# A change to a kernel

A Trainium2 kernel in Tile. Each change is traced through the code before it is run; then its result is given, and at the end why.

## The inputs

From the reference program:

~~~python
D_MODEL = 1024
BATCH = 1
SEQ = 512
DEPTH = 2
GRID_W = 64
CTX_LEN = 256
N_BRANCH = 4
MIX_W = D_MODEL // 2
HEAD_DIM = 64
S5_GROUP_CH = 16
S5_GROUPS = MIX_W // S5_GROUP_CH
S5_STATE = 64
S5_DT_MIN = 1e-3
S5_DT_MAX = 1e-1
CONV_W = 3
NA_HEADS = MIX_W // HEAD_DIM
NA_ROWS = 8
NA_COLS = 16
GQA_Q_HEADS = MIX_W // HEAD_DIM
GQA_KV_HEADS = 2
GQA_KV_W = GQA_KV_HEADS * HEAD_DIM
ATTN_BLOCK = 128
WINDOW = 128
ROPE_BASE = 10000.0
ROPE_PAIRS = HEAD_DIM // 4
EPS = 1e-6
NEG_INF = -1e30
BRANCH_NAMES = ("s5", "conv", "na", "gqa")
PROJ_LAYOUT = (
    ("s5_u", MIX_W), ("s5_gate", MIX_W),
    ("conv_v", MIX_W), ("conv_b", MIX_W), ("conv_c", MIX_W), ("conv_gate", MIX_W),
    ("na_q", MIX_W), ("na_k", MIX_W), ("na_v", MIX_W), ("na_gate", MIX_W),
    ("gqa_q", MIX_W), ("gqa_k", GQA_KV_W), ("gqa_v", GQA_KV_W), ("gqa_gate", MIX_W),
    ("merge_s5", D_MODEL), ("merge_conv", D_MODEL), ("merge_na", D_MODEL), ("merge_gqa", D_MODEL),
)
~~~

The reference program's inputs, by name, type and shape:

~~~text
x: float32 [1, 512, 1024]
c: float32 [1, 1024]
ctx: float32 [1, 256, 1024]
c_ctx: float32 [1024]
norm_g: float32 [2, 1024]
w_ada: float32 [2, 1024, 3072]
b_ada: float32 [2, 3072]
w_in: float32 [2, 1024, 10496]
s5_a_re: float32 [2, 2, 32, 64]
s5_a_im: float32 [2, 2, 32, 64]
s5_log_dt: float32 [2, 2, 32]
s5_b_re: float32 [2, 2, 32, 64, 16]
s5_b_im: float32 [2, 2, 32, 64, 16]
s5_c_re: float32 [2, 2, 32, 16, 64]
s5_c_im: float32 [2, 2, 32, 16, 64]
s5_d: float32 [2, 32, 16]
s5_w_glu: float32 [2, 512, 512]
conv_w: float32 [2, 3, 512]
conv_b: float32 [2, 512]
na_q_g: float32 [2, 64]
na_k_g: float32 [2, 64]
na_rel_bias: float32 [2, 8, 15, 31]
gqa_q_g: float32 [2, 64]
gqa_k_g: float32 [2, 64]
gqa_sink: float32 [2, 8]
w_br: float32 [2, 4, 512, 1024]
w_out: float32 [2, 1024, 1024]
~~~

## The kernel

This version passes the check below. Parts that the changes do not touch are left out, as marked.

~~~python
# ... lines 1 to 5 stand in the diff
import concourse.tile as tile
from concourse import mybir
from concourse.bass_utils import run_bass_kernel_spmd
F32 = mybir.dt.float32
F32R = mybir.dt.float32r
AF = mybir.ActivationFunctionType
OP = mybir.AluOpType
PSUM = bass.MemoryType.PSUM
L = 2
D = 1024
SEQ = 512
CTX = 256
TOK = CTX + SEQ
NEG = -1e30
EPS = 1e-6
KD = D // 128
U_BR, U_OUT, U_GLU, N_UNITS = 82, 98, 106, 108
S5_U, S5_GATE, CV_V, CV_B, CV_C, CV_GATE = 0, 4, 8, 12, 16, 20
NA_Q, NA_K, NA_V, NA_GATE, GQ_Q, GQ_K, GQ_V, GQ_GATE, MERGE = 24, 28, 32, 36, 40, 44, 45, 46, 50
C_BADA, C_G, C_CONVB, C_CONVW, C_NAQ, C_NAK, C_GQQ, C_GQK, C_SINK, N_COLS = 0, 24, 32, 36, 48, 49, 50, 51, 52, 60
B_S5, B_CONV, B_NA, B_GQA = 0, 1, 2, 3
NA_KEYS = [(0, 2), (0, 3), (1, 4), (2, 4)]
Q = 8
NCH = TOK // Q
CC = CTX // Q
SG = 4
TWO_PI_4 = [1.5703125, 0.00048375129699707031, 7.5495336018e-08]
def layouts(x, c, ctx, c_ctx, norm_g, w_ada, b_ada, w_in, s5_a_re, s5_a_im, s5_log_dt,
# ... lines 34 to 37 left out
    xc = np.concatenate([ctx[0], x[0]], axis=0)
# ... lines 39 to 41 left out
    cols = np.zeros((L, 128, N_COLS), f)
# ... lines 43 to 46 left out
    for n, g in ((C_NAQ, na_q_g), (C_NAK, na_k_g), (C_GQQ, gqa_q_g), (C_GQK, gqa_k_g)):
        cols[:, :, n] = np.tile(g, (1, 2))
# ... lines 49 to 52 left out
    br = w_br.reshape(L, 4, 4, 128, 8, 128).transpose(0, 1, 4, 3, 2, 5)
    wu[:, 82:98] = br.reshape(L, 16, 2, 128, 4, 128).transpose(0, 1, 3, 2, 4, 5).reshape(L, 16, 128, 8, 128)
    wu[:, 98:106] = w_out.reshape(L, KD, 128, 8, 128).transpose(0, 3, 2, 1, 4)
    gl = s5_w_glu.reshape(L, 4, 128, 4, 128).transpose(0, 3, 2, 1, 4)
    wu[:, 106:108] = gl.reshape(L, 2, 2, 128, 4, 128).transpose(0, 1, 3, 2, 4, 5).reshape(L, 2, 128, 8, 128)
    a["wu"] = wu.reshape(L, N_UNITS, 128, D)
    sp = np.empty((L, 128, 3, 2, 32), f)
    for n, p in enumerate((s5_a_re, s5_a_im)):
        sp[:, :, n] = np.tile(p.transpose(0, 3, 1, 2), (1, 2, 1, 1))
# ... lines 62 to 73 left out
    r, cl = np.divmod(np.arange(128), 16)
    bias = np.full((L, 8, 4, 128, 384), NEG, f)
    for j, (k0, k1) in enumerate(NA_KEYS):
        qr, qc = r, j * 16 + cl
        kr = np.concatenate([r for _ in range(k0, k1)])
        kc = np.concatenate([b * 16 + cl for b in range(k0, k1)])
# ... lines 80 to 100 left out
    cos, sin = np.cos(ang).astype(f).T, np.sin(ang).astype(f).T
    k[:, 1285:1797] = np.tile(cos, (4, 1))
    k[:, 1797:2309] = np.concatenate([-sin, sin, -sin, sin], axis=0)
    a["kc"] = k
    return a
class Net:
    def __init__(self, tc, nc, ap, ctx, dbg):
        self.tc, self.nc, self.ap, self.dbg = tc, nc, ap, dbg
# ... lines 109 to 125 stand in the diff
    def t3(self, pool, name, tag=None, bufs=None, dt=F32):
        return pool.tile([128, TOK], dt, name=name, tag=tag or name, bufs=bufs)
    def unit(self, l, i):
        nc, p = self.nc, self.perm
        with self.tc.high_priority():
            raw = p.tile([128, D], F32, name="wraw", bufs=2)
            nc.sync.dma_start(raw, self.ap["wu"][l, i])
            hi = p.tile([128, D], F32R, name="whi", bufs=2)
            lo = p.tile([128, D], F32R, name="wlo", bufs=2)
            nc.scalar.copy(hi, raw)
            self.lo_eng.tensor_tensor(lo, raw, hi.bitcast(F32), op=OP.subtract)
        return hi, lo
# ... lines 138 to 141 left out
    def dense(self, w, k0, nk, xh, xl, parts):
        nc = self.nc
        out = {}
        for q in parts:
            s = slice(CTX, TOK) if q == "l" else slice(0, CTX)
            o = self.ps.tile([128, 512], F32, name="p" + q, bufs=2 if q == "l" else 1)
            out[q] = o[:, :s.stop - s.start]
            n = 0
            for k in range(nk):
                c = slice((k0 + k) * 128, (k0 + k + 1) * 128)
                for a, b in ((w[0], xh), (w[0], xl), (w[1], xh)):
                    nc.tensor.matmul(out[q], a[:, c], b[k][:, s], start=n == 0, stop=n == 3 * nk - 1)
                    n += 1
        return out
    def proj(self, l, i, parts):
        return self.dense(self.unit(l, i), 0, KD, self.hh, self.hl, parts)
    @staticmethod
    def span(parts):
        return slice(0 if "c" in parts else CTX, TOK if "l" in parts else CTX)
    @staticmethod
    def sl(q):
        return slice(CTX, TOK) if q == "l" else slice(0, CTX)
# ... lines 164 to 171 stand in the diff
            nc.sync.dma_start(cv, self.ap["cv"].rearrange("a b -> () a b").to_broadcast([128, 2, D]))
            nc.scalar.activation(sc, cv, AF.Tanh, scale=0.5)
            nc.vector.scalar_tensor_tensor(sc.rearrange("p a b -> p (a b)"), sc.rearrange("p a b -> p (a b)"), 1.0,
                                           cv.rearrange("p a b -> p (a b)"), op0=OP.add, op1=OP.mult)
            nc.vector.tensor_scalar(sc, sc, 0.5, None, op0=OP.mult)
        self.siluc = sc
    def adaln(self, l, pool, blocks, vecs):
        nc = self.nc
        if l not in self.mod:
            self.mod[l] = self.perm.tile([128, 24, 2], F32, name=f"mod{l}")
        m = self.mod[l]
        for b in blocks:
            w = pool.tile([128, D], F32, name="wada", bufs=2)
            nc.sync.dma_start(w, self.ap["wada"][l, b])
            for v in vecs:
                j = pool.tile([128, D], F32, name="wadaj", bufs=1)
                nc.vector.scalar_tensor_tensor(j, w, 1.0, self.siluc[:, v], op0=OP.mult, op1=OP.mult,
                                               accum_out=m[:, b, v:v + 1])
        s = slice(blocks[0], blocks[-1] + 1)
        badd = self.cols[:, l, C_BADA + s.start:C_BADA + s.stop]
        for v in vecs:
            nc.vector.tensor_tensor(m[:, s, v], m[:, s, v], badd, op=OP.add)
            if s.start == 8:
                nc.vector.scalar_tensor_tensor(m[:, s, v], m[:, s, v], 1.0, self.cols[:, l, C_G:C_G + 8],
                                               op0=OP.add, op1=OP.mult)
            if s.start == 16:
                nc.vector.tensor_scalar(m[:, s, v], m[:, s, v], 0.25, None, op0=OP.mult)
    def norm(self, l, pool, xs, q):
        nc = self.nc
        n = self.sl(q).stop - self.sl(q).start
        nb = n // 128
        v = 0 if q == "l" else 1
        sums = self.ps.tile([128, 512], F32, name="M")
        for k in range(KD):
            sq = pool.tile([128, 512], F32, name="nsq", bufs=2)[:, :n]
            nc.scalar.activation(sq, xs[k], AF.Square)
            if k == 0:
                keep = []
            keep.append(sq)
            for b in range(nb):
                nc.tensor.matmul(sums[:, b * 8 + k:b * 8 + k + 1], sq[:, b * 128:(b + 1) * 128], self.ones[:, 0:1],
                                 start=True, stop=True)
        t = pool.tile([128, 8], F32, name="ntiny", bufs=4)
        nc.vector.tensor_reduce(t[:, :nb], sums[:, :8 * nb].rearrange("p (b k) -> p b k", k=8),
                                axis=mybir.AxisListType.X, op=OP.add)
        nc.vector.tensor_scalar(t[:, :nb], t[:, :nb], 1.0 / D, EPS, op0=OP.mult, op1=OP.add)
        r = pool.tile([128, 8], F32, name="ntiny", bufs=4)
        nc.gpsimd.tensor_tensor(r[:, :nb], t[:, :nb], self.mhalf.to_broadcast([128, nb]), op=OP.pow)
        rb = self.ps.tile([128, 512], F32, name="T", bufs=2)
        for b in range(nb):
            nc.tensor.transpose(rb[:, b * 128:(b + 1) * 128], r[:, b:b + 1].to_broadcast([128, 128]), self.ident)
        rs = pool.tile([128, 512], F32, name="nrs", bufs=1)[:, :n]
        nc.scalar.copy(rs, rb[:, :n])
        m = self.mod[l]
        s = self.sl(q)
        for k in range(KD):
            h = pool.tile([128, 512], F32, name="nh", bufs=3)[:, :n]
            nc.gpsimd.tensor_tensor(h, xs[k], rs, op=OP.mult)
            nc.vector.tensor_scalar(h, h, m[:, 8 + k, v:v + 1], m[:, k, v:v + 1], op0=OP.mult, op1=OP.add)
            self.split(self.hh[k][:, s], self.hl[k][:, s], h)
    def new_h(self):
# ... lines 233 to 243 stand in the diff
        if scale == 1.0:
# ... lines 245 to 281 stand in the diff
            d = dst[:, self.sl(q)]
            if q == "l" and na:
                nc.scalar.copy(d.rearrange("p (b r c) -> p r b c", b=4, r=8),
                               z[q].rearrange("p (r b c) -> p r b c", r=8, b=4))
            else:
                nc.scalar.copy(d, z[q])
    def qk_unit(self, l, pool, blk, gain, parts, na, scale, stacks):
        nc = self.nc
        sp = self.span(parts)
        b0 = sp.start // 128
        nb = 6 - b0
        z = self.proj(l, blk, parts)
        raw = self.t3(pool, "qraw", tag="qt", bufs=5)
        self.evac(raw, z, parts, na)
        sq = self.t3(pool, "qsq", tag="qt", bufs=5)
        nc.gpsimd.tensor_tensor(sq[:, sp], raw[:, sp], raw[:, sp], op=OP.mult)
        sums = self.ps.tile([128, 512], F32, name="M")
        for b in range(nb):
            c = (b0 + b) * 128
            nc.tensor.matmul(sums[:, 2 * b:2 * b + 2], sq[:, c:c + 128], self.blk1, start=True, stop=True)
        t = pool.tile([128, 12], F32, name="qtiny", bufs=4)
        s2 = 1.0 / (scale * scale)
        nc.vector.tensor_scalar(t[:, :2 * nb], sums[:, :2 * nb], s2 / 64, EPS * s2, op0=OP.mult, op1=OP.add)
        r = pool.tile([128, 12], F32, name="qtiny", bufs=4)
        nc.gpsimd.tensor_tensor(r[:, :2 * nb], t[:, :2 * nb], self.mhalf.to_broadcast([128, 2 * nb]), op=OP.pow)
        rw = self.t3(pool, "qrw", tag="qt", bufs=5)
        nc.gpsimd.tensor_copy(rw[:, :nb * 128].rearrange("p (b c) -> p b c", c=64),
                              r[:, :2 * nb][:, :, None].to_broadcast([128, 2 * nb, 64]))
        n = self.t3(pool, "qn", tag="qt", bufs=5)
        g = self.cols[:, l, gain:gain + 1]
        for q in parts:
            s = self.sl(q)
            rb = self.ps.tile([128, 512], F32, name="T", bufs=2)
            for b in range(s.start // 128, s.stop // 128):
                nc.tensor.transpose(rb[:, b * 128 - s.start:b * 128 - s.start + 128],
                                    rw[:, (b - b0) * 128:(b - b0 + 1) * 128], self.ident)
            nc.vector.scalar_tensor_tensor(n[:, s], raw[:, s], g, rb[:, :s.stop - s.start], op0=OP.mult, op1=OP.mult)
        if not na:
            sw = self.t3(pool, "qsw", tag="qt", bufs=5)
            s = self.sl("l")
            for a, b in ((0, 32), (32, 0), (64, 96), (96, 64)):
                nc.sync.dma_start(sw[a:a + 32, s], n[b:b + 32, s])
            nc.gpsimd.tensor_tensor(n[:, s], n[:, s], self.cos, op=OP.mult)
            nc.gpsimd.tensor_tensor(sw[:, s], sw[:, s], self.sin, op=OP.mult)
            nc.vector.tensor_tensor(n[:, s], n[:, s], sw[:, s], op=OP.add)
        hi, lo = self.t3(pool, "qhi", bufs=1, dt=F32R), self.t3(pool, "qlo", bufs=1, dt=F32R)
        self.split(hi[:, sp], lo[:, sp], n[:, sp])
        for dst, part, src, h in stacks:
            s = (hi if src == "h" else lo)[h * 64:(h + 1) * 64, sp]
            nc.sync.dma_start(dst[part * 64:(part + 1) * 64, sp].bitcast(F32), s.bitcast(F32))
    def k_stacks(self, pool):
        kh = [self.t3(pool, f"kh{h}", bufs=1, dt=F32R) for h in range(2)]
        kl = [self.t3(pool, f"kl{h}", bufs=1, dt=F32R) for h in range(2)]
        return kh, kl, [(d[h], a, s, h) for d, s in ((kh, "h"), (kl, "l")) for h in range(2) for a in range(2)]
    def q_stacks(self, pool):
        qs = [self.t3(pool, f"qs{h}", bufs=1, dt=F32R) for h in range(2)]
        return qs, [(qs[h], a, s, h) for h in range(2) for a, s in ((0, "h"), (1, "l"))]
    def v_unit(self, l, pool, blk, na):
        nc = self.nc
        z = self.proj(l, blk, "cl")
        raw = self.t3(pool, "vraw", tag="qt", bufs=5)
        self.evac(raw, z, "cl", na)
        vh = pool.tile([128, 6, 128], F32R, name="vh", bufs=1)
# ... lines 345 to 352 stand in the diff
    def attend(self, pool, qs, kh, kl, vh, vl, vc, qtok, k0, k1, bias, sink, dst):
        nc = self.nc
        n = (k1 - k0) * 128
        S = self.ps.tile([128, 1024], F32, name="S")
        qa = qs[:, qtok:qtok + 128]
        for i, k in enumerate((kh, kl)):
            if n:
                nc.tensor.matmul(S[:, 512 - n:512], qa, k[:, CTX + k0 * 128:CTX + k1 * 128], start=i == 0, stop=i == 1)
        for i, k in enumerate((kh, kl)):
            nc.tensor.matmul(S[:, 512:768], qa, k[:, :CTX], start=i == 0, stop=i == 1)
# ... lines 363 to 365 left out
        nc.vector.tensor_tensor_reduce(s[:, a:640], S[:, 512 - n:768], bias, 1.0, -3.0e38, op0=OP.add, op1=OP.max,
# ... lines 367 to 379 left out
        nb = (k1 - k0) + 2
        for b0 in range(0, nb, 4):
            b1 = min(nb, b0 + 4)
            T = self.ps.tile([128, 512], F32, name="T", bufs=2)
            for b in range(b0, b1):
                nc.tensor.transpose(T[:, (b - b0) * 128:(b - b0 + 1) * 128], s[:, a + b * 128:a + (b + 1) * 128], self.ident)
            c = slice(b0 * 128, b1 * 128)
            self.split(ph[:, c], pl[:, c], T[:, :(b1 - b0) * 128])
        o = self.ps.tile([128, 512], F32, name="M")
        i = 0
        for b in range(nb):
# ... lines 391 to 398 stand in the diff
        part = y[h * 64:(h + 1) * 64]
        def f(o):
            if j < 0:
                nc.scalar.copy(part[:, (j + 2) * 128:(j + 3) * 128], o)
            elif na:
                nc.scalar.copy(part[:, CTX:].rearrange("p (r b c) -> p b r c", r=8, b=4)[:, j],
                               o.rearrange("p (r c) -> p r c", c=16))
# ... lines 406 to 465 stand in the diff
        n = 2 * ng
        raw = pool.tile([128, 3, 2, ng], F32, name="sraw", bufs=1)
        for d in range(2):
            nc.sync.dma_start(raw[:, :, d], self.ap["s5p"][l][:, :, d, g0:g0 + ng])
        flat = lambda i: raw[:, i].rearrange("p d g -> p (d g)")
        are, aim, ldt = flat(0), flat(1), flat(2)
        cnt = [0]
        def T(k=1, keep=None):
# ... lines 474 to 512 left out
        sq = tt(ts(aq, -1.0, 2.0, OP.mult, OP.add), q, OP.mult, out=T(keep="sq"))
        sn = tt(tt(s0, cq, OP.mult), tt(c0, sq, OP.mult), OP.add, out=T(keep="sn"))
        cs = tt(tt(c0, cq, OP.mult), tt(s0, sq, OP.mult), OP.subtract, out=T(keep="cs"))
        P = {}
# ... lines 517 to 519 left out
        tt(mag, cs, OP.mult, out=pr[:, 1])
        tt(mag, sn, OP.mult, out=pi[:, 1])
# ... lines 522 to 566 left out
        for t_ in (bi_, ai_):
            f = t_.rearrange("p a b -> p (a b)")
            V.tensor_scalar(f, f, self.sigma, None, op0=OP.mult)
        rho = mag
# ... lines 571 to 587 stand in the diff
        ng = P["ng"]
        c0 = g0 - P["g0"]
        m, gm = divmod(g0, 8)
        W = SG * NCH
        T3 = lambda: self.t3(pool, "s5", tag="s5", bufs=self.ns5)
        u = T3()
        uf = u[:, :W].rearrange("p (g c) -> p g c", g=SG)
        ub = u[:, W:].rearrange("p (g c) -> p g c", g=SG)
        for g in range(SG):
            r0 = (gm + g) * 16
            nc.sync.dma_start(uf[:, g], ud[m, r0:r0 + 16].rearrange("i (s c) -> s i c", s=Q))
        V.tensor_copy(ub[:, :, :CC], uf[:, :, :CC][:, :, ::-1])
        V.tensor_copy(ub[:, :, CC:], uf[:, :, CC:][:, :, ::-1])
        mt = pool.tile([128, 4, 2, SG, 16], F32, name="smt", bufs=1)
# ... lines 602 to 638 left out
            o = self.ps.tile([128, 512], F32, name="T", bufs=2)
# ... lines 640 to 646 left out
            o = self.ps.tile([128, 512], F32, name="T", bufs=2)
# ... lines 648 to 659 left out
        C, S = T3(), T3()
        t1 = T3()
        v4 = lambda t: t.rearrange("p (e a b) -> p e a b", e=2 * SG, a=12)
        for d in range(2):
            cs = slice(d * ng + c0, d * ng + c0 + SG)
            half = lambda t: v4(t)[:, d * SG:(d + 1) * SG]
            A = lambda t: t[:, 0:12, cs].rearrange("p a e -> p e a")[:, :, :, None].to_broadcast([128, SG, 12, 8])
# ... lines 667 to 680 left out
            o = self.ps.tile([128, 512], F32, name="T", bufs=2)
# ... lines 682 to 684 left out
        xs = T3()
# ... lines 686 to 688 left out
        G.tensor_tensor(xs, xs, S, op=OP.mult)
        V.tensor_tensor(x, x, xs, op=OP.add)
        gt = T3()
        V.tensor_tensor_scan(gt, R, x, 0.0, op0=OP.mult, op1=OP.add)
# ... lines 693 to 695 left out
        V.tensor_tensor(gt, gt, C, op=OP.mult)
        G.tensor_tensor(gs, gs, S, op=OP.mult)
# ... lines 698 to 702 left out
        V.tensor_tensor(hv[:, 1, :, :CC - 1], av[:, 1, :, :CC - 1][:, :, ::-1], bv[:, 1, :, :CC - 1][:, :, ::-1],
                        op=OP.subtract)
        V.tensor_tensor(hv[:, 1, :, CC:], av[:, 1, :, CC - 1:NCH - 1][:, :, ::-1], bv[:, 1, :, CC - 1:NCH - 1][:, :, ::-1],
                        op=OP.subtract)
        a = CC if l == L - 1 else 0
        o = self.ps.tile([128, 512], F32, name="T", bufs=2)
        for g in range(SG):
            og = o[:, g * NCH + a:(g + 1) * NCH]
            nc.tensor.matmul(og, TT[:, g], uf[:, g, a:], start=True, stop=False)
            nc.tensor.matmul(og, WO[:, 0, g, 1:9].rearrange("p k i -> p (k i)"), hv[:, 0, g, a:], start=False, stop=False)
            nc.tensor.matmul(og, WO[:, 1, g, 0:8].rearrange("p k i -> p (k i)"), hv[:, 1, g, a:], start=False, stop=True)
        yo = T3()
# ... lines 715 to 733 stand in the diff
                yv = y.rearrange("p (t c) -> p t c", t=Q)
                for g in range(8):
                    nc.sync.dma_start(yv[g * 16:(g + 1) * 16, :, a:],
                                      yd[m, :, g].rearrange("(t o) c -> o t c", o=16)[:, :, a:])
                q = self.t3(pool, "s5", tag="s5", bufs=self.ns5)
                qv = q.rearrange("p (t c) -> p t c", t=Q)
# ... lines 740 to 753 stand in the diff
        for i in range(2):
            w = self.unit(l, U_GLU + i)
# ... lines 756 to 791 stand in the diff
        sp = self.span(parts)
        ah = [self.t3(pool, f"ah{k}", dt=F32R) for k in range(KD)]
        al = [self.t3(pool, f"al{k}", dt=F32R) for k in range(KD)]
        for k in range(KD):
            self.split(ah[k][:, sp], al[k][:, sp], acc[k][:, sp])
        for m in range(8):
            x = xnew(m)
            nc.sync.dma_start(x[:, sp], xold(m)[:, sp])
            z = self.dense(self.unit(l, U_OUT + m), 0, KD, ah, al, parts)
            for q in parts:
                nc.vector.scalar_tensor_tensor(x[:, self.sl(q)], z[q], self.mod[l][:, 16 + m, (0 if q == "l" else 1):(1 if q == "l" else 2)],
                                               x[:, self.sl(q)], op0=OP.mult, op1=OP.add)
def body(tc, nc, ap, dbg=()):
    with ExitStack() as ctx:
        net = Net(tc, nc, ap, ctx, dbg)
# ... lines 807 to 839 stand in the diff
                if l < L - 1:
                    for m in range(8):
                        nc.sync.dma_start(xd[m], xn[m])
                        net.dump(f"x{l}{m}", xn[m])
                    with tc.tile_pool(name=f"nm_{l}", bufs=1) as p:
                        for q in "cl":
                            net.norm(l + 1, p, [x[:, net.sl(q)] for x in xn], q)
                else:
                    for m in range(8):
                        nc.sync.dma_start(ap["out"][m], xn[m][:, CTX:])
# ... lines 850 to 866 left out
~~~

## The check

Each version is built for the chip and then run in the instruction-level simulator with its race detector on. The run must end, and the outputs must be finite and agree with the reference within bounds. A version can fail by a data race, a semaphore race, a deadlock, NaN or inf, wrong values, a read of memory that it has not written, or a refusal by the build. The simulator fills memory that was never written with NaN and refuses most reads of bytes that still belong to an earlier tile. Tile gives a tile its slot at its first write; tiles of one tag take their slots in the order in which the code first writes them, while other ready work may be reordered; a deadlock over slots is found when the kernel is built.

## Change 1, to the kernel above

~~~diff
--- before.py
+++ after.py
@@ -1,5 +1,5 @@
 import math
-from contextlib import ExitStack
+from contextlib import ExitStack, nullcontext
 import numpy as np
 import concourse.bacc as bacc
 import concourse.bass as bass
@@ -109,17 +109,19 @@
         pool = lambda name, **k: ctx.enter_context(tc.tile_pool(name=name, bufs=1, **k))
         self.perm = pool("perm")
         self.ps = pool("ps", space=PSUM)
-        nc_ = self.perm.tile([128, 2309], F32, name="kc")
-        nc.sync.dma_start(nc_, ap["kc"])
-        k = nc_
+        k = self.perm.tile([128, 133], F32, name="kc")
+        nc.sync.dma_start(k, ap["kc"][:, :133])
         self.sigma, self.mhalf, self.econst = k[:, 0:1], k[:, 1:2], k[:, 2:3]
         self.blk1, self.ident = k[:, 3:5], k[:, 5:133]
-        self.gmask, self.gmask3, self.zeros = k[:, 133:773], k[:, 773:1285], k[:, 901:1157]
-        self.cos, self.sin = k[:, 1285:1797], k[:, 1797:2309]
         self.cols = self.perm.tile([128, L, N_COLS], F32, name="cols")
         nc.sync.dma_start(self.cols, ap["cols"].rearrange("l p n -> p l n"))
         self.mod = {}
         self.gd = {}
+    def attention_constants(self, pool):
+        k = pool.tile([128, 2176], F32, name="kb")
+        self.nc.sync.dma_start(k, self.ap["kc"][:, 133:])
+        self.gmask, self.gmask3, self.zeros = k[:, 0:640], k[:, 640:1152], k[:, 768:1024]
+        self.cos, self.sin = k[:, 1152:1664], k[:, 1664:2176]
     def dump(self, name, t):
         if name in self.dbg:
             self.nc.sync.dma_start(self.ap[name], t)
@@ -164,8 +166,8 @@
     def split(self, hi, lo, src, e=None):
         self.nc.scalar.copy(hi, src)
         (e or self.nc.vector).tensor_tensor(lo, src, hi.bitcast(F32), op=OP.subtract)
-    def silu_c(self):
-        nc, p = self.nc, self.perm
+    def silu_c(self, p):
+        nc = self.nc
         sc = p.tile([128, 2, D], F32, name="siluc")
         with self.tc.tile_pool(name="sc", bufs=1) as q:
             cv = q.tile([128, 2, D], F32, name="cvb")
@@ -233,11 +235,12 @@
         p = self.perm
         self.hh = [self.t3(p, f"hh{k}", dt=F32R) for k in range(KD)]
         self.hl = [self.t3(p, f"hl{k}", dt=F32R) for k in range(KD)]
-    def gate(self, l, i, br, m, y, parts, scale=1.0, order="r"):
-        nc, p = self.nc, self.perm
+    def gate(self, l, pool, i, br, m, y, parts, scale=1.0, tags=(("gt", 2), ("ghi", 1), ("glo", 1))):
+        nc, p = self.nc, pool
         sp = self.span(parts)
         z = self.proj(l, i, parts)
-        t = self.t3(p, "gt", bufs=2)
+        (n0, b0), (n1, b1), (n2, b2) = tags
+        t = self.t3(p, n0, bufs=b0)
         for q in parts:
             nc.scalar.activation(t[:, self.sl(q)], z[q], AF.Tanh, scale=0.5)
             nc.vector.scalar_tensor_tensor(t[:, self.sl(q)], t[:, self.sl(q)], 1.0, z[q], op0=OP.add, op1=OP.mult)
@@ -245,37 +248,40 @@
             nc.gpsimd.tensor_tensor(t[:, sp], t[:, sp], y[:, sp], op=OP.mult)
         else:
             nc.vector.scalar_tensor_tensor(t[:, sp], t[:, sp], scale, y[:, sp], op0=OP.mult, op1=OP.mult)
-        hi, lo = self.t3(p, "ghi", bufs=1, dt=F32R), self.t3(p, "glo", bufs=1, dt=F32R)
+        hi, lo = self.t3(p, n1, bufs=b1, dt=F32R), self.t3(p, n2, bufs=b2, dt=F32R)
         self.split(hi[:, sp], lo[:, sp], t[:, sp])
         if (l, br) not in self.gd:
             self.gd[l, br] = self.tc.dram_tile([4, 2, 128, TOK], F32, name=f"gd{l}{br}")
         g = self.gd[l, br]
         nc.sync.dma_start(g[m, 0][:, sp], hi[:, sp].bitcast(F32))
         nc.sync.dma_start(g[m, 1][:, sp], lo[:, sp].bitcast(F32))
-    def conv(self, l, pool, parts):
+    def conv(self, l, pool, parts, m):
         nc = self.nc
         sp = self.span(parts)
-        for m in range(4):
-            z = self.proj(l, CV_V + m, parts)
-            v = self.t3(pool, "cvv", bufs=1)
-            for q in parts:
-                nc.scalar.copy(v[:, self.sl(q)], z[q])
-            z = self.proj(l, CV_C + m, parts)
-            for q in parts:
-                nc.vector.tensor_tensor(v[:, self.sl(q)], z[q], v[:, self.sl(q)], op=OP.mult)
-            y = self.t3(pool, "cvy", bufs=1)
-            w = lambda t: self.cols[:, l, C_CONVW + 4 * t + m:C_CONVW + 4 * t + m + 1]
-            nc.vector.tensor_scalar(y[:, sp], v[:, sp], w(1), self.cols[:, l, C_CONVB + m:C_CONVB + m + 1],
-                                    op0=OP.mult, op1=OP.add)
-            for q in parts:
-                s = self.sl(q)
-                a, b = slice(s.start, s.stop - 1), slice(s.start + 1, s.stop)
-                nc.vector.scalar_tensor_tensor(y[:, b], v[:, a], w(0), y[:, b], op0=OP.mult, op1=OP.add)
-                nc.vector.scalar_tensor_tensor(y[:, a], v[:, b], w(2), y[:, a], op0=OP.mult, op1=OP.add)
-            z = self.proj(l, CV_B + m, parts)
-            for q in parts:
-                nc.vector.tensor_tensor(y[:, self.sl(q)], z[q], y[:, self.sl(q)], op=OP.mult)
-            self.gate(l, CV_GATE + m, B_CONV, m, y, parts)
+        z = self.proj(l, CV_V + m, parts)
+        v = self.t3(pool, "cvv", bufs=1)
+        for q in parts:
+            nc.scalar.copy(v[:, self.sl(q)], z[q])
+        yield
+        z = self.proj(l, CV_C + m, parts)
+        for q in parts:
+            nc.vector.tensor_tensor(v[:, self.sl(q)], z[q], v[:, self.sl(q)], op=OP.mult)
+        y = self.t3(pool, "cvy", bufs=1)
+        w = lambda t: self.cols[:, l, C_CONVW + 4 * t + m:C_CONVW + 4 * t + m + 1]
+        nc.vector.tensor_scalar(y[:, sp], v[:, sp], w(1), self.cols[:, l, C_CONVB + m:C_CONVB + m + 1],
+                                op0=OP.mult, op1=OP.add)
+        for q in parts:
+            s = self.sl(q)
+            a, b = slice(s.start, s.stop - 1), slice(s.start + 1, s.stop)
+            nc.vector.scalar_tensor_tensor(y[:, b], v[:, a], w(0), y[:, b], op0=OP.mult, op1=OP.add)
+            nc.vector.scalar_tensor_tensor(y[:, a], v[:, b], w(2), y[:, a], op0=OP.mult, op1=OP.add)
+        yield
+        z = self.proj(l, CV_B + m, parts)
+        for q in parts:
+            nc.vector.tensor_tensor(y[:, self.sl(q)], z[q], y[:, self.sl(q)], op=OP.mult)
+        yield
+        self.gate(l, pool, CV_GATE + m, B_CONV, m, y, parts)
+        yield
     def evac(self, dst, z, parts, na):
         nc = self.nc
         for q in parts:
@@ -345,8 +351,9 @@
         vl = pool.tile([128, 6, 128], F32R, name="vl", bufs=1)
         for b0, b1 in ((0, 2), (2, 6)):
             o = self.ps.tile([128, 512], F32, name="T", bufs=2)
-            for b in range(b0, b1):
-                nc.tensor.transpose(o[:, (b - b0) * 128:(b - b0 + 1) * 128], raw[:, b * 128:(b + 1) * 128], self.ident)
+            with self.tc.issue_after(self.last_pv) if self.last_pv is not None else nullcontext():
+                for b in range(b0, b1):
+                    nc.tensor.transpose(o[:, (b - b0) * 128:(b - b0 + 1) * 128], raw[:, b * 128:(b + 1) * 128], self.ident)
             n = (b1 - b0) * 128
             self.split(vh[:, b0:b1].rearrange("p b c -> p (b c)"), vl[:, b0:b1].rearrange("p b c -> p (b c)"), o[:, :n])
         return vh, vl
@@ -391,8 +398,9 @@
             vb = 2 + k0 + b if b < k1 - k0 else b - (k1 - k0)
             c = slice(b * 128, (b + 1) * 128)
             for v, p in ((vh, ph), (vh, pl), (vl, ph)):
-                nc.tensor.matmul(o[:64, :128], v[:, vb, vc:vc + 64], p[:, c], start=i == 0, stop=i == 3 * nb - 1)
+                last = nc.tensor.matmul(o[:64, :128], v[:, vb, vc:vc + 64], p[:, c], start=i == 0, stop=i == 3 * nb - 1)
                 i += 1
+        self.last_pv = last.ins
         dst(o[:64, :128])
     def store_y(self, y, h, j, na):
         nc = self.nc
@@ -406,60 +414,114 @@
             else:
                 nc.scalar.copy(part[:, CTX + j * 128:CTX + (j + 1) * 128], o)
         return f
-    def na(self, l, pool, parts):
-        nc = self.nc
+    def na_setup(self, pool):
+        self.biases, self.nbias = [], 0
         for i in range(3):
-            b = pool.tile([128, 640], F32, name=f"bias{i}", bufs=1)
-            nc.gpsimd.memset(b[:, 384:], 0.0)
-            if i == 0:
-                biases = []
-            biases.append(b)
-        nbias = 0
-        for m in range(4):
-            kh, kl, ks = self.k_stacks(pool)
-            self.qk_unit(l, pool, NA_K + m, C_NAK, "cl", True, 1.0, ks)
-            vh, vl = self.v_unit(l, pool, NA_V + m, True)
-            qs, qst = self.q_stacks(pool)
-            self.qk_unit(l, pool, NA_Q + m, C_NAQ, parts, True, 0.125, qst)
-            y = self.t3(pool, "y", bufs=2)
-            for h in range(2):
-                for j in range(4):
-                    b = biases[nbias % 3]
-                    nbias += 1
-                    k0, k1 = NA_KEYS[j]
-                    a = 384 - (k1 - k0) * 128
-                    nc.sync.dma_start(b[:, a:384], self.ap["bias"][l, 2 * m + h, j][:, a:])
-                    self.attend(pool, qs[h], kh[h], kl[h], vh, vl, h * 64, CTX + j * 128, k0, k1, b[:, a:],
-                                None, self.store_y(y, h, j, True))
-                if "c" in parts:
-                    for j in (-2, -1):
-                        self.attend(pool, qs[h], kh[h], kl[h], vh, vl, h * 64, (j + 2) * 128, 0, 0, self.zeros,
-                                    None, self.store_y(y, h, j, True))
-            self.dump(f"yna{l}{m}", y)
-            self.gate(l, NA_GATE + m, B_NA, m, y, parts)
-    def gqa(self, l, pool, parts):
-        nc = self.nc
-        kh, kl, ks = self.k_stacks(pool)
+            b = pool.tile([128, 640], F32, name=f"bias{i}")
+            self.nc.gpsimd.memset(b[:, 384:], 0.0)
+            self.biases.append(b)
+    def na_k(self, l, pool, m, A):
+        A["kh"], A["kl"], ks = self.k_stacks(pool)
+        self.qk_unit(l, pool, NA_K + m, C_NAK, "cl", True, 1.0, ks)
+    def na_v(self, l, pool, m, A):
+        A["vh"], A["vl"] = self.v_unit(l, pool, NA_V + m, True)
+    def na_q(self, l, pool, m, parts, A):
+        A["qs"], qst = self.q_stacks(pool)
+        self.qk_unit(l, pool, NA_Q + m, C_NAQ, parts, True, 0.125, qst)
+    def na_tiles(self, l, pool, m, parts, A):
+        nc = self.nc
+        A["y"] = y = self.t3(pool, "y", bufs=2)
+        for h in range(2):
+            args = (pool, A["qs"][h], A["kh"][h], A["kl"][h], A["vh"], A["vl"], h * 64)
+            for j in range(4):
+                b = self.biases[self.nbias % 3]
+                self.nbias += 1
+                k0, k1 = NA_KEYS[j]
+                a = 384 - (k1 - k0) * 128
+                nc.sync.dma_start(b[:, a:384], self.ap["bias"][l, 2 * m + h, j][:, a:])
+                self.attend(*args, CTX + j * 128, k0, k1, b[:, a:], None, self.store_y(y, h, j, True))
+                yield
+            if "c" in parts:
+                for j in (-2, -1):
+                    self.attend(*args, (j + 2) * 128, 0, 0, self.zeros, None, self.store_y(y, h, j, True))
+                    yield
+        self.dump(f"yna{l}{m}", y)
+    def gqa_kv(self, l, pool, A):
+        A["kh"], A["kl"], ks = self.k_stacks(pool)
         self.qk_unit(l, pool, GQ_K, C_GQK, "cl", False, 1.0, ks)
-        vh, vl = self.v_unit(l, pool, GQ_V, False)
-        for m in range(4):
-            qs, qst = self.q_stacks(pool)
-            self.qk_unit(l, pool, GQ_Q + m, C_GQQ, parts, False, 0.125, qst)
-            y = self.t3(pool, "y", bufs=2)
-            kv = m // 2
-            for h in range(2):
-                sink = self.cols[:, l, C_SINK + 2 * m + h:C_SINK + 2 * m + h + 1]
-                for j in range(4):
-                    k0, k1 = max(0, j - 1), min(4, j + 2)
-                    mask = self.gmask3 if j == 3 else self.gmask[:, 128 if j == 0 else 0:]
-                    self.attend(pool, qs[h], kh[kv], kl[kv], vh, vl, kv * 64, CTX + j * 128, k0, k1, mask, sink,
-                                self.store_y(y, h, j, False))
-                if "c" in parts:
-                    for j in (-2, -1):
-                        self.attend(pool, qs[h], kh[kv], kl[kv], vh, vl, kv * 64, (j + 2) * 128, 0, 0, self.zeros,
-                                    sink, self.store_y(y, h, j, False))
-            self.dump(f"ygq{l}{m}", y)
-            self.gate(l, GQ_GATE + m, B_GQA, m, y, parts)
+        yield
+        A["vh"], A["vl"] = self.v_unit(l, pool, GQ_V, False)
+        yield
+    def gqa_q(self, l, pool, m, parts, A):
+        A["qs"], qst = self.q_stacks(pool)
+        self.qk_unit(l, pool, GQ_Q + m, C_GQQ, parts, False, 0.125, qst)
+    def gqa_tiles(self, l, pool, m, parts, A):
+        A["y"] = y = self.t3(pool, "y", bufs=2)
+        kv = m // 2
+        for h in range(2):
+            sink = self.cols[:, l, C_SINK + 2 * m + h:C_SINK + 2 * m + h + 1]
+            args = (pool, A["qs"][h], A["kh"][kv], A["kl"][kv], A["vh"], A["vl"], kv * 64)
+            for j in range(4):
+                k0, k1 = max(0, j - 1), min(4, j + 2)
+                mask = self.gmask3 if j == 3 else self.gmask[:, 128 if j == 0 else 0:]
+                self.attend(*args, CTX + j * 128, k0, k1, mask, sink, self.store_y(y, h, j, False))
+                yield
+            if "c" in parts:
+                for j in (-2, -1):
+                    self.attend(*args, (j + 2) * 128, 0, 0, self.zeros, sink, self.store_y(y, h, j, False))
+                    yield
+        self.dump(f"ygq{l}{m}", y)
+    def front(self, l, pool, parts):
+        self.attention_constants(pool)
+        self.na_setup(pool)
+        self.last_pv = None
+        A = [{} for _ in range(8)]
+        def one(f, *a):
+            f(*a)
+            yield
+        def gate(m):
+            i, br = (NA_GATE, B_NA) if m < 4 else (GQ_GATE, B_GQA)
+            return one(lambda: self.gate(l, pool, i + m % 4, br, m % 4, A[m]["y"], parts))
+        def qkv(m):
+            yield from one(self.na_k, l, pool, m, A[m])
+            yield from one(self.na_v, l, pool, m, A[m])
+            yield from one(self.na_q, l, pool, m, parts, A[m])
+        def gq(m):
+            if m == 0:
+                yield from self.gqa_kv(l, pool, A[4])
+            else:
+                for n in ("kh", "kl", "vh", "vl"):
+                    A[4 + m][n] = A[4][n]
+            yield from one(self.gqa_q, l, pool, m, parts, A[4 + m])
+        conv = lambda m: self.conv(l, pool, parts, m)
+        su = lambda m: one(self.s5_u, l, pool, m)
+        for _ in qkv(0):
+            pass
+        dense = [[qkv(1), conv(0)], [qkv(2), conv(1)], [qkv(3), gate(0)], [gq(0), gate(1), su(0)], [gq(1), gate(2), conv(2)],
+                 [gq(2), gate(3), conv(3)], [gq(3), gate(4), su(1)], [gate(5), su(2), su(3), gate(6)]]
+        for m in range(8):
+            tiles = self.na_tiles(l, pool, m, parts, A[m]) if m < 4 else self.gqa_tiles(l, pool, m - 4, parts, A[m])
+            nt = 2 * (4 + 2 * ("c" in parts))
+            units = [u for g in dense[m] for u in [g]]
+            self.weave(tiles, nt, units, self.units_in[m])
+        for _ in gate(7):
+            pass
+    units_in = [7, 7, 4, 5, 6, 6, 3, 4]
+    @staticmethod
+    def weave(a, na, gens, nb):
+        def chain():
+            for g in gens:
+                yield from g
+        b = chain()
+        done = 0
+        for i in range(na):
+            next(a, None)
+            while done < nb * (i + 1) // na:
+                next(b, None)
+                done += 1
+        for g in (a, b):
+            for _ in g:
+                pass
     def s5_prep(self, l, pool, g0, ng):
         nc = self.nc
         V, G = nc.vector, nc.gpsimd
@@ -571,17 +633,16 @@
         for st in range(3):
             rho = tt(rho, rho, OP.mult, out=T(keep=f"rho{st}"))
         return dict(pr=pr, pi=pi, fr=fr, fi=fi, br=br_, bi=bi_, ar=ar_, ai=ai_, rho=rho, g0=g0, ng=ng)
-    def s5_u(self, l, pool):
-        nc = self.nc
-        d = self.tc.dram_tile([4, 128, TOK], F32, name=f"ud{l}")
-        for m in range(4):
-            z = self.proj(l, S5_U + m, "cl")
-            u = self.t3(pool, "s5", tag="s5", bufs=self.ns5)
-            uv = u.rearrange("p (s c) -> p s c", s=Q)
-            nc.scalar.copy(uv[:, :, :CC], z["c"].rearrange("p (c s) -> p s c", s=Q))
-            nc.scalar.copy(uv[:, :, CC:], z["l"].rearrange("p (c s) -> p s c", s=Q))
-            nc.sync.dma_start(d[m], u)
-        return d
+    def s5_u(self, l, pool, m):
+        nc = self.nc
+        if m == 0:
+            self.ud = self.tc.dram_tile([4, 128, TOK], F32, name=f"ud{l}")
+        z = self.proj(l, S5_U + m, "cl")
+        u = self.t3(pool, "u", bufs=1)
+        uv = u.rearrange("p (s c) -> p s c", s=Q)
+        nc.scalar.copy(uv[:, :, :CC], z["c"].rearrange("p (c s) -> p s c", s=Q))
+        nc.scalar.copy(uv[:, :, CC:], z["l"].rearrange("p (c s) -> p s c", s=Q))
+        nc.sync.dma_start(self.ud[m], u)
     def s5_half(self, l, pool, P, g0, ud, yd):
         nc = self.nc
         V, G = nc.vector, nc.gpsimd
@@ -715,19 +776,17 @@
         yv = yo[:, :W].rearrange("p (g c) -> p g c", g=SG)[:, :, a:]
         nc.scalar.copy(yv, o[:, :W].rearrange("p (g c) -> p g c", g=SG)[:, :, a:])
         nc.sync.dma_start(yd[m, :, gm:gm + SG, a:], yv)
-    def s5(self, l, pool, parts):
-        nc = self.nc
-        sp = self.span(parts)
-        self.ns5 = 12
-        ud = self.s5_u(l, pool)
+    def s5_steps(self, l, pool, parts):
+        nc = self.nc
+        self.ns5 = 8
         yd = self.tc.dram_tile([4, 128, 8, NCH], F32, name=f"yd{l}")
-        g2, gh, gl = [], [], []
+        self.g2 = []
         a = CC if l == L - 1 else 0
-        PG = 16
+        PG = 8
         for g0 in range(0, 32, SG):
             if g0 % PG == 0:
                 P = self.s5_prep(l, pool, g0, PG)
-            self.s5_half(l, pool, P, g0, ud, yd)
+            self.s5_half(l, pool, P, g0, self.ud, yd)
             if g0 % 8 == 8 - SG:
                 m = g0 // 8
                 y = self.t3(pool, "s5", tag="s5", bufs=self.ns5)
@@ -740,14 +799,19 @@
                 self.dump(f"ys5{l}{m}", y)
                 va = lambda t: t[:, :, a:]
                 nc.scalar.activation(va(qv), va(yv), AF.Square)
-                nc.gpsimd.tensor_scalar(va(qv), va(qv), 0.044715, 1.0, op0=OP.mult, op1=OP.add)
-                nc.gpsimd.tensor_tensor(va(qv), va(qv), va(yv), op=OP.mult)
+                nc.vector.tensor_scalar(va(qv), va(qv), 0.044715, 1.0, op0=OP.mult, op1=OP.add)
+                nc.vector.tensor_tensor(va(qv), va(qv), va(yv), op=OP.mult)
                 nc.scalar.activation(va(qv), va(qv), AF.Tanh, scale=math.sqrt(2 / math.pi))
                 g = self.t3(pool, f"g2{m}")
                 nc.vector.scalar_tensor_tensor(g.rearrange("p (c t) -> p t c", t=Q)[:, :, a:], va(qv), 1.0, va(yv),
                                                op0=OP.add, op1=OP.mult)
-                g2.append(g)
-        for g in g2:
+                self.g2.append(g)
+            yield
+    def s5_glu(self, l, pool, parts):
+        nc = self.nc
+        sp = self.span(parts)
+        gh, gl = [], []
+        for g in self.g2:
             h_, l_ = (self.t3(pool, "s5", tag="s5", bufs=self.ns5, dt=F32R) for n in "hl")
             self.split(h_[:, sp], l_[:, sp], g[:, sp])
             gh.append(h_), gl.append(l_)
@@ -756,36 +820,51 @@
             for j in range(2):
                 m = 2 * i + j
                 z = self.dense(w, 4 * j, 4, gh, gl, parts)
-                t = self.t3(pool, "s5", tag="s5", bufs=self.ns5)
+                t = self.t3(pool, "mt", bufs=3)
                 for q in parts:
                     nc.scalar.activation(t[:, self.sl(q)], z[q], AF.Tanh, scale=0.25)
-                nc.vector.scalar_tensor_tensor(t[:, sp], t[:, sp], 1.0, g2[m][:, sp], op0=OP.add, op1=OP.mult)
-                self.dump(f"yglu{l}{m}", t)
-                self.gate(l, S5_GATE + m, B_S5, m, t, parts, scale=0.25)
-    def back(self, l, pa, pool, parts):
+                nc.vector.scalar_tensor_tensor(self.g2[m][:, sp], t[:, sp], 1.0, self.g2[m][:, sp], op0=OP.add, op1=OP.mult)
+                self.dump(f"yglu{l}{m}", self.g2[m])
+    def s5_gates(self, l, pool, parts):
+        for m in range(4):
+            self.gate(l, pool, S5_GATE + m, B_S5, m, self.g2[m], parts, scale=0.25,
+                      tags=(("mt", 3), ("s5", self.ns5), ("s5", self.ns5)))
+    def merge(self, l, pool, br, parts, acc):
         nc = self.nc
         sp = self.span(parts)
-        acc = [self.t3(pa, f"acc{k}") for k in range(KD)]
-        for n, br in enumerate((B_CONV, B_NA, B_GQA, B_S5)):
-            gh, gl = [], []
-            for m in range(4):
-                for lst, i, nm in ((gh, 0, "gh"), (gl, 1, "gl")):
-                    t = self.t3(pool, f"{nm}{m}", dt=F32R, bufs=1)
-                    nc.sync.dma_start(t[:, sp].bitcast(F32), self.gd[l, br][m, i][:, sp])
-                    lst.append(t)
-            for m in range(8):
-                z = self.proj(l, MERGE + br * 8 + m, parts)
-                t = self.t3(pool, "mt", bufs=3)
-                for q in parts:
-                    nc.scalar.activation(t[:, self.sl(q)], z[q], AF.Tanh, scale=0.5)
-                if m % 2 == 0:
-                    w = self.unit(l, U_BR + br * 4 + m // 2)
-                b = self.dense(w, 4 * (m % 2), 4, gh, gl, parts)
-                dst = acc[m] if n == 0 else t
-                for q in parts:
-                    nc.vector.scalar_tensor_tensor(dst[:, self.sl(q)], t[:, self.sl(q)], 1.0, b[q], op0=OP.add, op1=OP.mult)
-                if n:
-                    nc.gpsimd.tensor_tensor(acc[m][:, sp], acc[m][:, sp], t[:, sp], op=OP.add)
+        first = not acc
+        gh, gl = [], []
+        for m in range(4):
+            for lst, i, nm in ((gh, 0, "gh"), (gl, 1, "gl")):
+                t = self.t3(pool, f"{nm}{m}", dt=F32R, bufs=1)
+                nc.sync.dma_start(t[:, sp].bitcast(F32), self.gd[l, br][m, i][:, sp])
+                lst.append(t)
+        for m in range(8):
+            z = self.proj(l, MERGE + br * 8 + m, parts)
+            t = self.t3(pool, "mt", bufs=3)
+            for q in parts:
+                nc.scalar.activation(t[:, self.sl(q)], z[q], AF.Tanh, scale=0.5)
+            if m % 2 == 0:
+                w = self.unit(l, U_BR + br * 4 + m // 2)
+            b = self.dense(w, 4 * (m % 2), 4, gh, gl, parts)
+            if first:
+                acc.append(self.t3(self.pacc, f"acc{m}"))
+            dst = acc[m] if first else t
+            for q in parts:
+                nc.vector.scalar_tensor_tensor(dst[:, self.sl(q)], t[:, self.sl(q)], 1.0, b[q], op0=OP.add, op1=OP.mult)
+            if not first:
+                nc.gpsimd.tensor_tensor(acc[m][:, sp], acc[m][:, sp], t[:, sp], op=OP.add)
+            yield
+    def back(self, l, pool, parts):
+        acc = []
+        def merges():
+            for br in (B_CONV, B_NA, B_GQA):
+                yield from self.merge(l, pool, br, parts, acc)
+        self.weave(self.s5_steps(l, pool, parts), 32 // SG, [merges()], 24)
+        self.s5_glu(l, pool, parts)
+        self.s5_gates(l, pool, parts)
+        for _ in self.merge(l, pool, B_S5, parts, acc):
+            pass
         return acc
     def final(self, l, pool, acc, parts, xold, xnew):
         nc = self.nc
@@ -807,33 +886,34 @@
         net.ones = net.perm.tile([128, 1], F32, name="ones")
         nc.vector.memset(net.ones, 1.0)
         net.new_h()
-        net.silu_c()
         xd = tc.dram_tile([KD, 128, TOK], F32, name="xd")
-        with tc.tile_pool(name="pro", bufs=1) as p:
-            xs = [net.t3(p, f"x{k}") for k in range(KD)]
-            for k in range(KD):
-                nc.sync.dma_start(xs[k], ap["xc"][:, k])
-            for v, q in ((0, "l"), (1, "c")):
-                net.adaln(0, p, range(0, 8), (v,))
-                net.adaln(0, p, range(8, 16), (v,))
-                net.norm(0, p, [x[:, net.sl(q)] for x in xs], q)
         for l in range(L):
             parts = "cl" if l < L - 1 else "l"
-            with tc.tile_pool(name=f"s5_{l}", bufs=1) as p:
-                net.s5(l, p, parts)
-                net.conv(l, p, parts)
+            with ExitStack() as c1:
+                if l == 0:
+                    ps_ = c1.enter_context(tc.tile_pool(name="silu", bufs=1))
+                    net.silu_c(ps_)
+                    with tc.tile_pool(name="pro", bufs=1) as p:
+                        xs = [net.t3(p, f"x{k}") for k in range(KD)]
+                        for k in range(KD):
+                            nc.sync.dma_start(xs[k], ap["xc"][:, k])
+                        for v, q in ((0, "l"), (1, "c")):
+                            net.adaln(0, p, range(0, 8), (v,))
+                            net.adaln(0, p, range(8, 16), (v,))
+                            net.norm(0, p, [x[:, net.sl(q)] for x in xs], q)
+                p = c1.enter_context(tc.tile_pool(name=f"at_{l}", bufs=1))
+                net.front(l, p, parts)
                 if l == 0:
                     net.adaln(0, p, range(16, 24), (0, 1))
-            with tc.tile_pool(name=f"at_{l}", bufs=1) as p:
-                net.na(l, p, parts)
-                net.gqa(l, p, parts)
-                if l == 0:
                     for b in range(0, 24, 8):
                         net.adaln(1, p, range(b, b + 8), (0, 1) if b < 16 else (0,))
-            with tc.tile_pool(name=f"ac_{l}", bufs=1) as pa:
+            with ExitStack() as stack:
+                pa = stack.enter_context(tc.tile_pool(name=f"ac_{l}", bufs=1))
+                net.pacc = pa
                 with tc.tile_pool(name=f"bk_{l}", bufs=1) as p:
-                    acc = net.back(l, pa, p, parts)
-                xn = [net.t3(pa, f"xn{m}") for m in range(8)]
+                    acc = net.back(l, p, parts)
+                px = stack.enter_context(tc.tile_pool(name=f"xn_{l}", bufs=1))
+                xn = [net.t3(px, f"xn{m}") for m in range(8)]
                 with tc.tile_pool(name=f"fin_{l}", bufs=1) as p:
                     net.final(l, p, acc, parts, (lambda m: ap["xc"][:, m]) if l == 0 else (lambda m: xd[m]),
                               lambda m: xn[m])
~~~

### Trace

1. The diff, hunk by hunk.
- Import: adds `nullcontext`.
- `__init__`: `kc` shrinks to [128,133]; the masks, `cos` and `sin` move to `kb` [128,2176] in `attention_constants`.
- `silu_c`: `siluc` moves from `perm` to a passed pool.
- `gate`: `gt`, `ghi`, `glo` move to the caller's pool, with tags as parameters.
- `conv`: a generator for each m, with four yields.
- `v_unit`: transposes are issued after `last_pv`; PSUM tag `T` (2 slots), `vh`/`vl` (1 slot each).
- `attend`: records the last PV matmul.
- `na`/`gqa`: split into generators; `front` and `weave` interleave them. Tags `kh*`, `kl*`, `qs*`, `vh`, `vl` (bufs=1), `y` (2), `qt` (5), PSUM `M`, `S`, `T`, `pl`, `pc`.
- `s5_u`: per m, tag `u`, DRAM `self.ud`.
- `s5_steps`: `ns5` 12→8, `PG` 16→8, two GpSimd ops move to VectorE.
- `s5_glu`, `s5_gates`, `merge`, `back`: tag `mt` (3), `g2` updated in place, `acc` allocated lazily, merges woven with s5.
- `body`: new pool nesting `silu`/`pro`/`at_l`, and `xn_l`.

2. Constant offsets. The shift is 133: 133:773→0:640, 773:1285→640:1152, 901:1157→768:1024, 1285:1797→1152:1664, 1797:2309→1664:2176. All five match, and 2309−133 = 2176. `kb` is loaded at the top of each `front`, ahead of `qk_unit` and `attend`. `siluc` is read only by `adaln`, and every call stands inside `c1` at l = 0, so it is still live.

3. Yield counts against `units_in = [7, 7, 4, 5, 6, 6, 3, 4]`. `qkv` gives 3, `conv` 4, `gate` 1, `su` 1, `gq(0)` 3, the other `gq` 1. The rows sum to 7, 7, 4, 5, 6, 6, 3, 4, which agrees with the constant. Every `gate(k)` stands in a row m > k, so `A[k]["y"]` exists by then.

4. Trace order of `weave` at l = 0, m = 0: `na` = 12, `nb` = 7. The target `7*(i+1)//12` runs 0,1,1,2,2,3,4,4,5,5,6,7 for i = 0..11. The code is therefore traced as:
- attend 0, attend 1 (h=0, j=0,1)
- `na_k(1)`
- attend 2, attend 3
- `na_v(1)`
- attend 4, attend 5 (h=0, context)
- `na_q(1)`
- attend 6 (h=1, j=0), first conv step, and so on to attend 11.

At l = 1, `na` = 8 and the targets are 0,1,2,3,4,5,6,7, so `na_v(1)` follows attend 2, with five attends of m = 0 still to come.

5. Can the second `vh` get a slot? `vh = pool.tile([128, 6, 128], F32R, name="vh", bufs=1)` has one slot. The first `vh` (m = 0) is read by every attend of m = 0, including 4 to 11: `args = (pool, A["qs"][h], ..., A["vh"], A["vl"], h * 64)`. Its slot is free only after the PV matmuls of attend 11. The first write of the second `vh` is `self.split(vh[:, b0:b1]..., vl[:, b0:b1]..., o[:, :n])`, and it cannot be placed until then.

6. What does that pending split hold? It reads `o = self.ps.tile([128, 512], F32, name="T", bufs=2)`. The loop `for b0, b1 in ((0, 2), (2, 6))` takes two `T` tiles, named Ta and Tb here. Both are read only by splits into `vh`/`vl`, so each stays live until the `vh` slot comes free. `T` has two slots, and Ta and Tb fill both.

7. Do attends 4 to 11 need `T`? Each one runs `T = self.ps.tile([128, 512], F32, name="T", bufs=2)` and transposes `s` into it. The PV matmuls read `ph`/`pl`, which are split from that `T`. Attend 4 has `nb` = 0 + 2, so one `T` tile. In code order these tiles come after Ta and Tb, and tiles of one tag are first written in code order. The chain is:
- attend 4's `T` needs Ta or Tb released;
- that release needs the split into the second `vh`;
- that split needs the first `vh` released;
- that release needs the PV matmuls of attends 4 to 11;
- those matmuls need attend 4's `T`.

The chain returns to its start.

8. Does `issue_after` break the cycle? `self.last_pv = last.ins` is set at trace time. When `na_v(1)` is traced it holds the last PV matmul of attend 3, not that of attend 11. The edge holds the transposes into Ta and Tb behind attend 3 only. It does not move their first write behind attend 4's `T`, and an added edge can only delay an instruction. The cycle of step 7 stands.

9. The same question for `na_k(1)`. `kh0`, `kh1`, `kl0`, `kl1` have one slot each, and the m = 0 tiles are read up to attend 11. The stack DMAs `dst[part * 64:...]` wait for those slots while holding `qhi`/`qlo` (bufs=1). `na_q(1)` needs `qhi` next, so its split waits too, holding its `qn` in `qt`. Its `T` tiles are consumed by the `scalar_tensor_tensor` into `n`, so they could be released. Lines 363 to 365 and 367 to 379 are left out, so whether `attend` uses `qt` is not decided here. No second cycle is shown by the printed lines, and step 7 does not depend on one.

10. The `y` tag, 2 slots. `y` of m = 2 is first written by attend 0 of weave 2 and needs `y` of m = 0 released. That release needs the multiply in `gate(0)`, traced at the end of weave 2 (target 4 at i = 11). Attend 0's `store_y` copy holds `M` (one slot). `gate(0)` needs `proj` on `pl`/`pc` in code order, behind the projections of `qkv(3)`. Those are evacuated into `qt`: `qraw` of K, `vraw`, then `qraw` of Q. The K unit's `sums` waits on `M`, but its `qrw` and `qn` precede `vraw` in tag order and depend on `sums`. So `vraw` cannot be written first, and V's `z` is not freed. With `pc` at one slot at l = 0, the Q and gate projections stall. This is a second cycle, met later than the first.

11. `s5_glu` with `ns5` = 8. Four `g2` give eight `s5` tiles, all live through the `dense` calls: exactly 8 slots. `t` now uses `mt`, so it does not need a ninth. `gh`/`gl` are split from `g2` before the in-place update. `s5_gates` takes its `s5` tiles after the last `dense` has released them. Whether `s5_half` fits in 8 slots depends on lines left out.

12. Remaining items.
- The two ops moved to VectorE act on SBUF fp32 tiles from partition 0, which is legal.
- `ud[m]` is written for m = 0..3 in `front` before `back` reads it.
- `gd` for conv, na and gqa is complete before `merge`.
- `first = not acc` is evaluated at each generator's start, so it is true only for `B_CONV`.
- `PG` = 8 gives `c0` in {0, 4}.
- The SBUF total of `at_l` cannot be formed, because the tiles of `attend` are left out. It does gain `kb` (8704 B), `cvv`, `cvy`, `u` and the gate's `gt`, `ghi` and `glo`, while `perm` loses about as much.

13. Weighing. The `T`/`vh` cycle of step 7 follows from the slot counts and the code order on every schedule, and it arises in the first weave of layer 0. The `y`/`M` cycle of step 10 lies behind it. A refusal for space is possible but cannot be shown from the printed lines. The forecast is a deadlock over slots, found when the kernel is built.

Verdict before the run: it deadlocks (chance of passing: 5 in 100).

### Result

The version deadlocked.

~~~text
DeadlockException: Deadlock detected!
Tile kh1_799 (needed by I-893, InstDMACopy from kernel.py::337) is waiting for a slot of tag 'kh1' (without tag= or offset=, a tile's tag is its name) of pool 'at_0' (bufs=1); all of that tag's slots are held by kh1_450.
Tile kl1_801 (needed by I-897, InstDMACopy from kernel.py::337) is waiting for a slot of tag 'kl1' (without tag= or offset=, a tile's tag is its name) of pool 'at_0' (bufs=1); all of that tag's slots are held by kl1_452.
Tile vh_1037 (needed by I-1042, InstTensorCopy from kernel.py::167) is waiting for a slot of tag 'vh' (without tag= or offset=, a tile's tag is its name) of pool 'at_0' (bufs=1); all of that tag's slots are held by vh_609.
Tile T_1063 (needed by I-1064, InstMatmult from kernel.py::392) is waiting for a slot of tag 'T' (without tag= or offset=, a tile's tag is its name) of pool 'ps' (bufs=2); all of that tag's slots are held by T_1039, T_1044.
Tile S_1335 (needed by I-1336, InstMatmult from kernel.py::367) is waiting for a slot of tag 'S' (without tag= or offset=, a tile's tag is its name) of pool 'ps' (bufs=1); all of that tag's slots are held by S_1292.
Tile s_1297 (needed by I-1299, InstCustomDveAnt from kernel.py::373) is waiting for a slot of tag 's' (without tag= or offset=, a tile's tag is its name) of pool 'at_0' (bufs=3); all of that tag's slots are held by s_1054, s_1079, s_1202.
Tile pc_1920 (needed by I-1921, InstMatmult from kernel.py::155) is waiting for a slot of tag 'pc' (without tag= or offset=, a tile's tag is its name) of pool 'ps' (bufs=1); all of that tag's slots are held by pc_1744.
Tile whi_2170 (needed by I-2172, InstTensorCopy from kernel.py::137) is waiting for a slot of tag 'whi' (without tag= or offset=, a tile's tag is its name) of pool 'perm' (bufs=2); all of that tag's slots are held by whi_1916, whi_2041.
[cut]
~~~

## Trying a fix

Step 7: vh_1037 waits on vh_609, T_1039 and T_1044 fill tag T, and T_1063 waits. kh1_799 is step 9's slot, y step 10's. `dense` must trace QKV after its predecessor's tiles and gate(m) by row m + 1; second buffers would cost 24576 bytes. The message is cut.

~~~diff
--- before.py
+++ after.py
@@ -498,6 +498,7 @@
         for _ in qkv(0):
             pass
-        dense = [[qkv(1), conv(0)], [qkv(2), conv(1)], [qkv(3), gate(0)], [gq(0), gate(1), su(0)], [gq(1), gate(2), conv(2)],
-                 [gq(2), gate(3), conv(3)], [gq(3), gate(4), su(1)], [gate(5), su(2), su(3), gate(6)]]
+        dense = [[conv(0)], [gate(0), conv(1)], [gate(1)], [gate(2), su(0)], [gate(3), conv(2)],
+                 [gate(4), conv(3)], [gate(5), su(1)], [gate(6), su(2), su(3)]]
+        after = [qkv(1), qkv(2), qkv(3), gq(0), gq(1), gq(2), gq(3), ()]
         for m in range(8):
             tiles = self.na_tiles(l, pool, m, parts, A[m]) if m < 4 else self.gqa_tiles(l, pool, m - 4, parts, A[m])
@@ -505,7 +506,9 @@
             units = [u for g in dense[m] for u in [g]]
             self.weave(tiles, nt, units, self.units_in[m])
+            for _ in after[m]:
+                pass
         for _ in gate(7):
             pass
-    units_in = [7, 7, 4, 5, 6, 6, 3, 4]
+    units_in = [4, 5, 1, 2, 5, 5, 2, 3]
     @staticmethod
     def weave(a, na, gens, nb):
~~~

Every reused slot of kh, kl, vh, vl, qs, T and y now has its former holder's last use traced before the new first write, so code order is always a feasible schedule. Convolution, gates and s5_u stay woven with attention. No buffer is added. The remaining risk lies behind this fault: whether s5_half fits in eight s5 slots and whether the pools fit SBUF both rest on left-out lines. A pass is likely. Chance of passing: 82 in 100.

The patched version passed the check.

The run confirms that `dense` without the QKV units and with earlier gates builds and passes; it was not run on a chip. It cures the fault but orders more than needed: 15 of the 42 woven units are now traced between weaves. The tries' "must" is too strong for all of QKV: `v_unit`'s `self.proj` and `self.evac` touch neither `vh` nor `T`, so nothing printed stops them from staying woven. It is not shown to be needed for the gates either: with `qkv(3)` out of row 2, the projection of `gate(0)` no longer stands behind a unit that waits for `M`. Moving the gates was not tested alone.

## Why change 1 failed

The deciding rule comes from the check's account of Tile and from the message: a slot is taken at first write, in code order within a tag, and the next tile waits while it is held; for the tiles of this cycle it is held until the last reader ends. In the original kernel `v_unit` stood after all attends of the previous m, and each `self.gate` directly after its own tiles. That order kept one `vh` slot and two `y` slots enough.

On a chip. The build stops while the instructions are being ordered, so no program exists and nothing reaches a chip.

The trace in hindsight. Step 7 decided it, on the order of step 4 and the slot counts of steps 5 and 6.

Step 9 is false in "the m = 0 tiles are read up to attend 11": `A["kh"][h]` ends `kh0` and `kl0` at attend 5, and only `kh1` and `kl1` reach attend 11.

Step 10's cycle was not run alone; the patched version removes its ground twice, by tracing `gate(0)` in row 1 and by taking `qkv(3)` out of row 2. The patched version keeps `self.ns5 = 8` and every buffer count, and it passes, so step 11's doubt about slots and step 12's about space are settled: both fit.

To carry over. When a change traces the first write of a tile among the readers of the tile whose slot it must reuse, whatever the tag's `bufs`, list what the blocked first write holds, here both `T` slots, and check whether the remaining readers need those slots. An `issue_after` on a variable set at trace time names only the instruction traced so far.
